# A change to a kernel

A Trainium2 kernel in Tile. Each change is traced through the code before it is run; then its result is given, and at the end why.

## The inputs

From the reference program:

~~~python
D_MODEL = 1024
BATCH = 1
SEQ = 512
DEPTH = 1
CHUNK = 64
Q_BLOCK = 128
EPS = 1e-6
N_BRANCHES = 4
BRANCH_WIDTH = D_MODEL // 4
HEADS = 4
HEAD_DIM = BRANCH_WIDTH // HEADS
D_FF = 4 * D_MODEL
DN_DK = HEAD_DIM
DN_DV = HEAD_DIM
CONV_K = 4
MLA_NOPE = HEAD_DIM
MLA_ROPE = HEAD_DIM // 2
MLA_V = HEAD_DIM
MLA_Q_LORA = D_MODEL // 4
MLA_KV_LORA = D_MODEL // 8
ROPE_THETA = 10000.0
GLA_DK = HEAD_DIM // 2
GLA_DV = HEAD_DIM
GLA_RANK = 16
GLA_TAU = 16.0
FOX_DH = HEAD_DIM
IN_SIZES = (
    HEADS * (2 * DN_DK + DN_DV), HEADS * DN_DV, HEADS, HEADS,
    MLA_Q_LORA, MLA_KV_LORA, MLA_ROPE,
    HEADS * GLA_DK, HEADS * GLA_DK, HEADS * GLA_DV, HEADS * GLA_DV, GLA_RANK,
    HEADS * FOX_DH, HEADS * FOX_DH, HEADS * FOX_DH, HEADS,
)
IN_WIDTH = sum(IN_SIZES)
kernel_name = 'hybrid_gated_parallel_mixer_block'
_drawn_inputs = setup_inputs
def setup_inputs(seed: int = 0) -> dict:
    key = jax.random.key(seed)
    ks = jax.random.split(key, 24)
    L, D, f32 = DEPTH, D_MODEL, jnp.float32
    def nrm(i, shape, scale):
        return jax.random.normal(ks[i], shape, f32) * scale
    def gain(i, shape):
        return 1.0 + 0.1 * jax.random.normal(ks[i], shape, f32)
    conv_width = HEADS * (2 * DN_DK + DN_DV)
    dt = jnp.exp(jax.random.uniform(ks[7], (L, HEADS), f32, math.log(1e-3), math.log(1e-1)))
    return {
        'x': nrm(0, (BATCH, SEQ, D), 1.0),
        'norm_mix_pre': gain(1, (L, D)),
        'norm_mix_post': gain(2, (L, D)),
        'norm_mlp_pre': gain(3, (L, D)),
        'norm_mlp_post': gain(4, (L, D)),
        'w_in': nrm(5, (L, D, IN_WIDTH), D ** -0.5),
        'dn_conv': nrm(8, (L, CONV_K, conv_width), CONV_K ** -0.5),
        'dn_a_log': jnp.log(jax.random.uniform(ks[6], (L, HEADS), f32, 1.0, 16.0)),
        'dn_dt_bias': dt + jnp.log(-jnp.expm1(-dt)),
        'dn_norm': gain(9, (L, DN_DV)),
        'mla_q_norm': gain(10, (L, MLA_Q_LORA)),
        'mla_w_q_up': nrm(11, (L, MLA_Q_LORA, HEADS * (MLA_NOPE + MLA_ROPE)), MLA_Q_LORA ** -0.5),
        'mla_kv_norm': gain(12, (L, MLA_KV_LORA)),
        'mla_w_kv_up': nrm(13, (L, MLA_KV_LORA, HEADS * (MLA_NOPE + MLA_V)), MLA_KV_LORA ** -0.5),
        'gla_w_gate_up': nrm(14, (L, GLA_RANK, HEADS * GLA_DK), GLA_RANK ** -0.5),
        'gla_gate_bias': nrm(15, (L, HEADS * GLA_DK), 0.1),
        'gla_norm': gain(16, (L, GLA_DV)),
        'fox_f_bias': jax.random.uniform(ks[17], (L, HEADS), f32, 1.0, 3.0),
        'w_branch_up': nrm(18, (L, N_BRANCHES, BRANCH_WIDTH, D), BRANCH_WIDTH ** -0.5),
        'w_gate': nrm(19, (L, N_BRANCHES, D, D), D ** -0.5),
        'b_gate': nrm(20, (L, N_BRANCHES, D), 0.1),
        'w_out': nrm(21, (L, D, D), D ** -0.5),
        'w_mlp_in': nrm(22, (L, D, D_FF), D ** -0.5),
        'w_mlp_out': nrm(23, (L, D_FF, D), D_FF ** -0.5),
    }
def setup_inputs(seed=0):
    import zlib
    import numpy as np
    out = dict(_drawn_inputs(seed))
    spreads = {}
    factors = {'mla_q_norm': 4.922,
     'mla_kv_norm': 3.642,
     'gla_gate_bias': 9.902,
     'dn_norm': 3.928,
     'gla_w_gate_up': 4.146,
     'gla_norm': 3.641,
     'fox_f_bias': 24.096}
    for name, (base, spread) in spreads.items():
        noise = np.random.default_rng([zlib.crc32(name.encode()), seed]).standard_normal(out[name].shape)
        drawn = base * np.exp(spread * noise) if base else spread * noise
        out[name] = jnp.asarray(drawn.astype(out[name].dtype))
    for name, factor in factors.items():
        out[name] = (out[name] * factor).astype(out[name].dtype)
    return out
~~~

## The kernel

This version passes the check below. Parts that the changes do not touch are left out, as marked.

~~~python
import math
from contextlib import ExitStack
import concourse.bass as bass
import concourse.tile as tile
from concourse import mybir
from concourse._compat import with_exitstack
F32 = mybir.dt.float32
F32R = mybir.dt.float32r
I32 = mybir.dt.int32
AF = mybir.ActivationFunctionType
ALU = mybir.AluOpType
AX = mybir.AxisListType
PSUM = bass.MemoryType.PSUM
P = 128
D = 1024
S = 512
KD = D // P
NT = S // P
H = 4
C = 64
NCH = S // C
DFF = 4 * D
EPS = 1e-6
NEG = -1.0e30
DN_Q, DN_Z, DN_B, DN_A = 0, 768, 1024, 1028
M_CQ, M_CKV, M_KPE = 1032, 1288, 1416
G_Q, G_K, G_V, G_G, G_LR = 1448, 1576, 1704, 1960, 2216
X_Q, X_K, X_V, X_F = 2232, 2488, 2744, 3000
_CO = {}
# ... lines 30 to 41 stand in the diff
    import numpy as np
    c = np.zeros((P, NCONST), np.float32)
    def put(name, a):
        o, w = _CO[name]
        c[:, o:o + w] = a
    i = np.arange(P)
    s, q = i[:, None], i[None, :]
    same = (s // C) == (q // C)
    put("ident", np.eye(P))
    put("maskA", np.where(same & (q > s), 0.0, NEG))
    put("maskQ", np.where(same & (q >= s), 0.0, NEG))
    put("maskF", np.where(q <= s, 0.0, NEG))
# ... lines 54 to 72 left out
    rowc = np.zeros((P, 4), np.float32)
    rowc[96:100, 0] = -1.0
    rowc[100:104, 0] = 1.0
    rowc[104:108, 0] = -1.0
    rowc[0:4, 1] = -math.log(8.0)
    rowc[:, 2] = EPS
    put("rowc", rowc)
    t = np.arange(S)
    dm = np.zeros((P, S), np.float32)
    dm[:] = (t % C != 0)[None, :]
    dm[96:100] = 1.0
    dm[104:108] = 0.0
    put("dmask", dm)
    inv = 1.0 / (np.float32(10000.0) ** (np.arange(0, 32, 2, dtype=np.float32) / np.float32(32)))
    ang = t.astype(np.float32)[None, :] * inv.astype(np.float32)[:, None]
# ... lines 88 to 113 stand in the diff
    pe, dve, act, pool, sp = nc.tensor, nc.vector, nc.scalar, nc.gpsimd, nc.sync
    dbg = dbg or {}
    def mark(name):
        if "marks" in dbg:
            dbg["marks"].append((int(nc.next_id()), name))
    def dump(name, ap):
        if name in dbg:
            sp.dma_start(out=dbg[name], in_=ap)
    const = ctx.enter_context(tc.tile_pool(name="const", bufs=1))
    wpool = ctx.enter_context(tc.tile_pool(name="wpool", bufs=1))
    big = ctx.enter_context(tc.tile_pool(name="big", bufs=1))
    small = ctx.enter_context(tc.tile_pool(name="small", bufs=1))
    psp = ctx.enter_context(tc.tile_pool(name="psp", bufs=1, space=PSUM))
    def ps_acc():
        return psp.tile([P, 512], F32, name="acc", tag="acc", bufs=3)
    def ps_sm():
        return psp.tile([P, 512], F32, name="sm", tag="sm", bufs=5)
    def big_tile(name, dt):
        return big.tile([P, KD, S], dt, name=name, tag="big", bufs=2)
    def tiny(name, cols=1):
        return small.tile([P, cols], F32, name=name, tag=f"tiny{cols}", bufs=8)
    def split(hi, lo, src, hi_src=None):
        act.copy(out=hi, in_=src)
# ... lines 137 to 143 stand in the diff
    xs = []
    for t in range(NT):
# ... lines 146 to 155 stand in the diff
    pool.dma_start(out=vrow[V_QN:V_QN + 2], in_=vr(I["mla_q_norm"][0]))
    pool.dma_start(out=vrow[V_KN:V_KN + 1], in_=I["mla_kv_norm"])
    pool.dma_start(out=vrow[V_GB:V_GB + 1], in_=I["gla_gate_bias"])
    for e in range(2):
        pool.dma_start(out=vrow[V_DN:V_DN + 1, C * e:C * e + C], in_=I["dn_norm"])
        pool.dma_start(out=vrow[V_GN:V_GN + 1, C * e:C * e + C], in_=I["gla_norm"])
    rowb = const.tile([P, 4], F32, name="rowb")
    pool.memset(rowb, 0.0)
    colv = lambda a: a.rearrange("l h -> h l")
# ... lines 165 to 182 stand in the diff
    vec = lambda r: vecs[:, r:r + 1]
    vecn = lambda r: vneg[:, r:r + 1]
    w_in = I["w_in"][0]
    def raw_tile():
        return wpool.tile([P, 1024], F32, name="raw", tag="raw", bufs=4)
    def raw_cols(w, c0):
        rv = raw_tile().rearrange("p (k c) -> p k c", k=KD)
        sp.dma_start(out=rv, in_=w.rearrange("(k p) c -> p k c", p=P)[:, :, c0:c0 + P])
        return rv
    def w_split(rv):
        hi = wpool.tile([P, 1024], F32R, name="whi", tag="whi", bufs=3)
        lo = wpool.tile([P, 1024], F32R, name="wlo", tag="wlo", bufs=3)
        shape = rv.shape
        n = 1
        for d in shape[1:]:
            n *= d
        if len(shape) == 3:
            hv = hi[:, 0:n].rearrange("p (k c) -> p k c", k=shape[1])
            lv = lo[:, 0:n].rearrange("p (k c) -> p k c", k=shape[1])
        else:
            hv, lv = hi[:, 0:n], lo[:, 0:n]
        split(hv, lv, rv)
        return hv, lv
    def stat_tiles(w, c0, ncol):
        for c in range(c0, c0 + ncol, P):
            yield w_split(raw_cols(w, c))
# ... lines 209 to 212 left out
    def proj(wt, rh, rl, sl=slice(0, S)):
        ps = ps_acc()
        hi, lo = wt
        for k in range(KD):
            mm3(ps[:, sl], hi[:, k], lo[:, k], rh[:, k, sl], rl[:, k, sl], k == 0, k == KD - 1)
        return ps
    hh = big_tile("hh", F32R)
    hl = big_tile("hl", F32R)
# ... lines 221 to 225 left out
    def transpose_norm(src, dh, dl, t, gain_row, scratch):
        ssq = tiny("ssq")
        hb = scratch.tile([P, D], F32, name="hb", tag="hb", bufs=3)
        act.activation(out=hb, in_=src, func=AF.Square, accum_out=ssq)
        r = rms_cols(ssq, D, "rstd")
        dve.tensor_scalar(out=hb, in0=src, scalar1=r, scalar2=None, op0=ALU.mult)
        for g in range(2):
            ps = ps_sm()
            for k in range(4):
                kk = g * 4 + k
                pe.transpose(out=ps[:, k * P:(k + 1) * P], in_=hb[:, kk * P:(kk + 1) * P], identity=ident)
            for k in range(4):
                kk = g * 4 + k
                ts = slice(t * P, (t + 1) * P)
                act.activation(out=dh[:, kk, ts], in_=ps[:, k * P:(k + 1) * P], func=AF.Copy, scale=vec(gain_row + kk))
# ... lines 241 to 274 stand in the diff
            rv = raw_tile().rearrange("p (k c) -> p k c", k=4)
            sp.dma_start(out=rv, in_=w_in.rearrange("(k p) c -> p k c", p=P)[:, 4 * a:4 * a + 4, c0:c0 + 256])
            ws.append(w_split(rv))
        for t in range(NT):
            ps = ps_acc()
            for k in range(KD):
                hi, lo = ws[k // 4]
                ts = slice(t * P, (t + 1) * P)
                mm3(ps[:, 0:256], hh[:, k, ts], hl[:, k, ts], hi[:, k % 4], lo[:, k % 4], k == 0, k == KD - 1)
            act.copy(out=vtok[g][:, t], in_=ps[:, 0:256])
    def silu(dst, src):
        sg = tmp("sg")
        act.activation(out=sg, in_=src, func=AF.Exp, scale=-1.0)
        act.activation(out=sg, in_=sg, func=AF.Ln, bias=1.0)
        act.activation(out=sg, in_=sg, func=AF.Exp, scale=-1.0)
        dve.tensor_tensor(out=dst, in0=src, in1=sg, op=ALU.mult)
    def softplus(dst, z, rows):
        e, l, m = tmp("sp_e")[rows], tmp("sp_l")[rows], tmp("sp_m")[rows]
        act.activation(out=e, in_=z, func=AF.Abs)
        act.activation(out=e, in_=e, func=AF.Exp, scale=-1.0)
        act.activation(out=l, in_=e, func=AF.Ln, bias=1.0)
        dve.tensor_scalar(out=m, in0=e, scalar1=-0.25, scalar2=1.0 / 3.0, op0=ALU.mult, op1=ALU.add)
        dve.tensor_tensor(out=m, in0=m, in1=e, op=ALU.mult)
        dve.scalar_tensor_tensor(out=m, in0=m, scalar=-0.5, in1=e, op0=ALU.add, op1=ALU.mult)
        dve.scalar_tensor_tensor(out=m, in0=m, scalar=1.0, in1=e, op0=ALU.add, op1=ALU.mult)
        dve.tensor_scalar(out=e, in0=e, scalar1=1.0 / 32.0, scalar2=None, op0=ALU.is_lt)
        dve.copy_predicated(out=l, mask=e.bitcast(I32), data=m)
        dve.scalar_tensor_tensor(out=dst, in0=z, scalar=0.0, in1=l, op0=ALU.max, op1=ALU.add)
    mark("dnproj")
    qkvT = []
    for m, wt in enumerate(stat_tiles(w_in, DN_Q, 768)):
        ps = proj(wt, hh, hl)
        y = tmp("conv")
        dve.tensor_scalar(out=y, in0=ps, scalar1=vec(V_CONV + 18 + m), scalar2=None, op0=ALU.mult)
        for j in range(3):
            sh = 3 - j
            dve.scalar_tensor_tensor(out=y[:, sh:], in0=ps[:, 0:S - sh], scalar=vec(V_CONV + 6 * j + m),
                                     in1=y[:, sh:], op0=ALU.mult, op1=ALU.add)
        o = slot("qkvT", "qkvT", 6)
        silu(o, y)
        qkvT.append(o)
    mark("misc")
    mraw = raw_tile().rearrange("p (k c) -> p k c", k=KD)
    pool.memset(mraw, 0.0)
    wv = w_in.rearrange("(k p) c -> p k c", p=P)
    for dst, src, n in ((0, M_KPE, 32), (32, M_KPE + 16, 16), (48, M_KPE, 16), (64, G_LR, 16),
                        (96, X_F, 4), (100, DN_A, 4), (104, DN_B, 4)):
# ... lines 322 to 341 stand in the diff
                      in0=gch[:, :, C - 1:C].broadcast_to([32, NCH, C]), in1=gch, op=ALU.subtract)
    ps = ps_sm()
    for m in range(4):
        sq = tmp("sq")
        act.activation(out=sq, in_=qkvT[m], func=AF.Square)
        pe.matmul(out=ps[0:32], lhsT=cv("ind", 32 * m, 32 * m + 32), rhs=sq, start=m == 0, stop=m == 3)
    act.activation(out=RF[0:32], in_=ps[0:32], func=AF.Ln, bias=eps_col[0:32])
    dve.tensor_scalar(out=RF[0:32], in0=RF[0:32], scalar1=-0.5,
                      scalar2=cst[0:32, _CO["rowc"][0] + 1:_CO["rowc"][0] + 2], op0=ALU.mult, op1=ALU.add)
    act.copy(out=RS[0:32], in_=RF[0:32])
    dve.tensor_tensor(out=RS[32:64], in0=RF[0:32], in1=RS[0:32].bitcast(F32), op=ALU.subtract)
    act.copy(out=RS[R9], in_=RF[R9])
    dve.tensor_tensor(out=RS[64:96], in0=RF[R9], in1=RS[R9].bitcast(F32), op=ALU.subtract)
    dump("RF", RF)
    mark("cols")
    cols = br.tile([P, NT, 16], F32, name="cols")
    ps = ps_sm()
    for j in range(NT):
        pe.matmul(out=ps[:, 16 * j:16 * j + 16], lhsT=RF[:, j * P:(j + 1) * P], rhs=cv("selcol"),
                  start=j == 0, stop=j == NT - 1, skip_group_check=True)
    pv = ps[:, 0:16 * NT].rearrange("p (j c) -> p j c", c=16)
    dve.tensor_copy(out=cols[:, :, 0:4], in_=pv[:, :, 0:4])
    act.activation(out=cols[:, :, 4:16], in_=pv[:, :, 4:16], func=AF.Exp)
# ... lines 365 to 378 stand in the diff
            dve.scalar_tensor_tensor(out=w_[:, js], in0=ps[:, js], scalar=cols[:, j, h:h + 1], in1=cv(mask),
                                     op0=ALU.add, op1=ALU.add)
        act.activation(out=w_, in_=w_, func=AF.Exp)
        p, r = h // 2, slice(C * (h % 2), C * (h % 2) + C)
        ps2 = ps_sm()
        for j in range(NT):
            js = slice(j * P, (j + 1) * P)
            pe.matmul(out=ps2[:, js], lhsT=qkvT[2 + p][r, js], rhs=qkvT[rhs_i + p][r, js], start=j == 0,
                      stop=j == NT - 1, skip_group_check=True)
        dve.tensor_tensor(out=dst, in0=ps2, in1=w_, op=ALU.mult)
    dram = ctx.enter_context(tc.tile_pool(name="dram", bufs=1, space=bass.MemoryType.DRAM))
    d_a = dram.tile([8, 16, 16, 16], F32, name="d_a")
    d_x = dram.tile([2, 8, 16, 16, 16], F32, name="d_x")
    QK = []
    ATs = br.tile([P, H * NT, P], F32, name="ATs")
    XD = [br.tile([P, H * NT, P], F32, name=f"XD{z}") for z in range(2)]
    for z in range(2):
        pool.memset(XD[z], 0.0)
# ... lines 397 to 403 stand in the diff
    mark("inv16")
    zat = tmp("zat").rearrange("p (z s c) -> p z s c", z=2, s=16)
    za, zt = zat[:, 0], zat[:, 1]
    zx = tmp("zx").rearrange("p (z s c) -> p z s c", z=2, s=16)
    sp.dma_start(out=za, in_=d_a.rearrange("b g s c -> (b g) s c"))
    z0 = zx[:, 0]
    dve.memset(z0, 0.0)
    dve.memset(z0.rearrange("p s c -> p (s c)")[:, 0:256:17], 1.0)
    for c in range(15, 0, -1):
        w_ = 16 - c
        dve.tensor_tensor(out=zt[:, 0:c, 0:w_], in0=za[:, 0:c, c:c + 1].broadcast_to([P, c, w_]),
                          in1=z0[:, c:c + 1, c:16].broadcast_to([P, c, w_]), op=ALU.mult)
        dve.tensor_tensor(out=z0[:, 0:c, c:16], in0=z0[:, 0:c, c:16], in1=zt[:, 0:c, 0:w_], op=ALU.subtract)
    dve.tensor_copy(out=zx[:, 1], in_=z0.rearrange("p s c -> p c s"))
    sp.dma_start(out=d_x.rearrange("z b g s c -> (b g) z (s c)"), in_=zx.rearrange("p z s c -> p z (s c)"))
    for z in (1, 0):
        for b in range(8):
            bs = slice(16 * b, 16 * b + 16)
            sp.dma_start(out=XD[z][bs, :, bs], in_=d_x[z, b].rearrange("g s c -> s g c"))
# ... lines 423 to 436 stand in the diff
    kbg, vb = qkvT[2:4], qkvT[4:6]
    ktl = [slot("ktl", "ktl", 2) for _ in range(2)]
    for src, outs in ((kbg, ((kbg, 4), (ktl, 12))), (vb, ((vb, 8),))):
        for p in range(2):
            ps = ps_sm()
            for j in range(NT):
                pe.transpose(out=ps[:, j * P:(j + 1) * P], in_=src[p][:, j * P:(j + 1) * P], identity=ident)
            for lst, c0 in outs:
                dve.tensor_tensor(
                    out=lst[p].rearrange("p (j e c) -> p j e c", j=NT, e=2),
                    in0=ps.rearrange("p (j e c) -> p j e c", j=NT, e=2),
                    in1=cols[:, :, c0 + 2 * p:c0 + 2 * p + 2].unsqueeze(3).broadcast_to([P, NT, 2, C]),
                    op=ALU.mult)
    mark("horner")
    wT = []
    for h in range(H):
        x16, y = flat(XD[0], h), flat(XD[1], h)
        ps = ps_sm()
# ... lines 455 to 470 left out
        ps = ps_sm()
# ... lines 472 to 476 left out
        act.copy(out=vb[p].rearrange("p (j e c) -> p j e c", j=NT, e=2)[:, :, e],
                 in_=ps[:, 0:256].rearrange("p (j c) -> p j c", c=C))
        ps = ps_sm()
# ... lines 480 to 484 left out
        act.copy(out=wT[p][C * e:C * e + C], in_=ps[C * e:C * e + C])
    mark("recur")
    u = vb
    oT = qd
# ... lines 489 to 493 left out
    for n in range(NCH):
# ... lines 495 to 510 left out
        if n < NCH - 1:
# ... lines 512 to 515 left out
            for e in range(2):
                es = slice(C * e, C * e + C)
                for p in range(2):
                    dve.scalar_tensor_tensor(out=nxt[es, p, es], in0=cur[es, p, es], scalar=cd[es, p, n:n + 1],
                                             in1=psk[es, p * P + C * e:p * P + C * e + C], op0=ALU.mult, op1=ALU.add)
        if o == 1:
            js = slice(j * P, (j + 1) * P)
            for h in range(H):
                p, e = h // 2, h % 2
                pe.matmul(out=pso[C * e:C * e + C, p * P:(p + 1) * P], lhsT=u[p][:, j * P + C * e:j * P + C * e + C],
                          rhs=QK[h][:, js], start=False, stop=h == 3, skip_group_check=True)
            for p in range(2):
                act.copy(out=oT[p][:, js], in_=pso[:, p * P:(p + 1) * P])
    def gate_proj(bi, zc0):
        for p, wt in enumerate(stat_tiles(w_in, zc0, 256)):
            psz = proj(wt, hh, hl)
            z = tmp("zb")
            act.copy(out=z, in_=psz)
            silu(brT[bi][:, p], z)
    def head_norm(bi, gain_row, oT):
        for p in range(2):
            sq = tmp("sq")
            act.activation(out=sq, in_=oT[p], func=AF.Square)
            ps = ps_sm()
            pe.matmul(out=ps, lhsT=cv("bd64"), rhs=sq, start=True, stop=True)
            act.activation(out=sq, in_=ps, func=AF.Ln, scale=1.0 / C, bias=eps_col)
            act.activation(out=sq, in_=sq, func=AF.Exp, scale=-0.5)
# ... lines 543 to 550 stand in the diff
            n = (j + 1) * P
            pts = []
            for e in range(2):
                ps = ps_sm()
                pe.matmul(out=ps[:, 0:n], lhsT=qT[e][0:rows, j * P:n], rhs=kT[e][0:rows, 0:n], start=True, stop=True)
                dve.tensor_tensor(out=ps[:, j * P:n], in0=ps[:, j * P:n], in1=mask, op=ALU.add)
                mx = tiny("mx")
                dve.tensor_reduce(out=mx, in_=ps[:, 0:n], axis=AX.X, op=ALU.max, negate=True)
                if scale != 1.0:
                    dve.tensor_scalar(out=mx, in0=mx, scalar1=scale, scalar2=None, op0=ALU.mult)
                pr = ap.tile([P, S], F32, name="prob", tag="prob", bufs=3)
                sm = tiny("rowsum")
                act.activation(out=pr[:, 0:n], in_=ps[:, 0:n], func=AF.Exp, bias=mx, scale=scale, accum_out=sm)
                dve.reciprocal(out=sm, in_=sm)
                dve.tensor_scalar(out=pr[:, 0:n], in0=pr[:, 0:n], scalar1=sm, scalar2=None, op0=ALU.mult)
                pst = ps_sm()
                for k in range(j + 1):
                    pe.transpose(out=pst[:, k * P:(k + 1) * P], in_=pr[:, k * P:(k + 1) * P], identity=ident)
                pt = ap.tile([P, S], F32, name="probT", tag="probT", bufs=4)
                act.copy(out=pt[:, 0:n], in_=pst[:, 0:n])
                pts.append(pt)
            psb = ps_sm()
            for e in range(2):
                for k in range(j + 1):
# ... lines 575 to 608 stand in the diff
    gB = gt_("gB")
    for n in range(NCH):
        cs = slice(C * n, C * n + C)
        dve.tensor_tensor_scan(out=gB[:, cs], data0=cv("ones", 0, C), data1=gz[:, cs], initial=0.0,
                               op0=ALU.mult, op1=ALU.add)
# ... lines 614 to 635 stand in the diff
        pe.transpose(out=ps[:, j * P:(j + 1) * P], in_=gt[:, j * P:(j + 1) * P], identity=ident)
    act.copy(out=ktg, in_=ps)
    at = []
    for h in range(H):
        hs = slice(32 * h, 32 * h + 32)
        a_ = gt_(f"gat{h}")
        pool.memset(a_, 0.0)
        ps = ps_sm()
        for j in range(NT):
            js = slice(j * P, (j + 1) * P)
            pe.matmul(out=ps[:, js], lhsT=k_in[hs, js], rhs=q_in[hs, js], start=j == 0, stop=j == NT - 1,
                      skip_group_check=True, tile_position=(32 * h, 0))
        dve.copy_predicated(out=a_.rearrange("p (j c) -> p j c", c=P),
                            mask=cv("inc").bitcast(I32).unsqueeze(1).broadcast_to([P, NT, P]),
# ... lines 650 to 653 left out
    for i in range(2):
        Sg.append(gp.tile([P, 256], F32, name=f"Sg{i}"))
    for n in range(NCH):
# ... lines 657 to 665 left out
        if n > 0:
            sm_ = gp.tile([P, 256], F32, name="Smask", tag="Smask", bufs=1)
            pool.tensor_tensor(out=sm_, in0=cur, in1=cv("bd32"), op=ALU.mult)
            for p in range(2):
                pe.matmul(out=pso[:, p * P + C * o:p * P + C * o + C], lhsT=sm_[:, p * P:(p + 1) * P],
                          rhs=q_in[:, C * n:C * n + C], start=False, stop=o == 1 and p == 1, skip_group_check=True)
        if n < NCH - 1:
            psk = ps_sm()
            pe.matmul(out=psk[:, 0:256], lhsT=ktg[rs, j * P:(j + 1) * P], rhs=vtok[0][rs, j], start=True, stop=True)
            if n == 0:
                dve.tensor_copy(out=nxt, in_=psk[:, 0:256])
            else:
                dve.scalar_tensor_tensor(out=nxt, in0=cur, scalar=cdg[:, n:n + 1], in1=psk[:, 0:256],
                                         op0=ALU.mult, op1=ALU.add)
# ... lines 680 to 696 stand in the diff
    for k in range(2):
        pool.tensor_copy(out=wq[:, k, 0:256].rearrange("p (h c) -> p h c", c=C), in_=wqv[:, k, :, 0:64])
        pool.tensor_copy(out=wq[:, k, 256:384].rearrange("p (h c) -> p h c", c=32), in_=wqv[:, k, :, 64:96])
        rot = wq[:, k, 384:512].rearrange("p (h c) -> p h c", c=32)
        pool.tensor_copy(out=rot[:, :, 0:16], in_=wqv[:, k, :, 80:96])
# ... lines 702 to 725 stand in the diff
        ps = ps_sm()
        for k in range(2):
            pe.matmul(out=ps, lhsT=wq[:, k, c0:c0 + P], rhs=cq[k], start=k == 0, stop=k == 1)
        return ps
    for p in range(2):
        ps = q_up(P * p)
        for e in range(2):
# ... lines 733 to 747 stand in the diff
        for e in range(2):
            act.copy(out=mk[2 * p + e][0:C], in_=ps[C * e:C * e + C])
    vm = mp_.tile([P, NT, 256], F32, name="vm")
    for t in range(NT):
        ps = ps_sm()
        pe.matmul(out=ps[:, 0:256], lhsT=ckv[:, t * P:(t + 1) * P], rhs=wkv[:, 1], start=True, stop=True)
        act.copy(out=vm[:, t], in_=ps[:, 0:256])
# ... lines 755 to 761 stand in the diff
    mpool = ctx.enter_context(tc.tile_pool(name="mpool", bufs=1, side="right"))
    def m_tile(name, dt):
        return mpool.tile([P, KD, S], dt, name=name, tag="mbig", bufs=2)
    mh = m_tile("mh", F32R)
    ml = m_tile("ml", F32R)
    upst = ExitStack()
    upool = upst.enter_context(tc.tile_pool(name="upool", bufs=1, side="right"))
    brh = [upool.tile([P, 2, S], F32R, name=f"brh{i}") for i in range(4)]
    brl = [upool.tile([P, 2, S], F32R, name=f"brl{i}") for i in range(4)]
    for i in range(4):
        for p in range(2):
            split(brh[i][:, p], brl[i][:, p], brT[i][:, p])
    for mp in range(KD):
        gts = {}
        for i in range(4):
# ... lines 777 to 783 stand in the diff
                gts[i, a] = g
        for a in range(1):
            m = mp
            rv = raw_tile().rearrange("p (k c) -> p k c", k=KD)
            sp.dma_start(out=rv, in_=I["w_branch_up"][0].rearrange("i (k p) c -> p (i k) c", p=P)[:, :, P * m:P * m + P])
            hi, lo = w_split(rv)
# ... lines 790 to 812 left out
    def rows_split(w, k, n):
        outs = []
# ... lines 815 to 820 left out
        ps = [[ps_acc() if 2 * t + c < 3 else ps_sm() for c in range(2)] for t in range(NT)]
# ... lines 822 to 861 left out
    for m, wt in enumerate(stat_tiles(I["w_mlp_in"][0], 0, DFF)):
# ... lines 863 to 865 left out
        ps = proj(wt, h2h, h2l)
        dst = u2[-1][:, m % 8]
# ... lines 868 to 878 left out
    def fin2(t, ps):
        post_norm(ps, gpost2, x1[:, t], x1[:, t])
        sp.dma_start(out=out[0, t * P:(t + 1) * P, :], in_=x1[:, t])
    rowproj(I["w_mlp_out"][0], DFF // P, u_split, fin2)
_INS = ['x', 'norm_mix_pre', 'norm_mix_post', 'norm_mlp_pre', 'norm_mlp_post', 'w_in', 'dn_conv', 'dn_a_log',
        'dn_dt_bias', 'dn_norm', 'mla_q_norm', 'mla_w_q_up', 'mla_kv_norm', 'mla_w_kv_up', 'gla_w_gate_up',
        'gla_gate_bias', 'gla_norm', 'fox_f_bias', 'w_branch_up', 'w_gate', 'b_gate', 'w_out', 'w_mlp_in', 'w_mlp_out']
_OUTS = [((1, 512, 1024), 'float32')]
def kernel(**inputs):
    import numpy as _np
    import concourse.bacc as _bacc
    import concourse.tile as _tile
    from concourse import mybir as _mybir
# ... lines 892 to 900 stand in the diff
    for i, (shape, dtype) in enumerate(_OUTS):
        dt = _mybir.dt.from_np(_np.dtype(dtype))
        outs.append(nc.dram_tensor(f"out_{i}_dram", shape, dt, kind="ExternalOutput").ap())
    with _tile.TileContext(nc) as tc:
        hybrid_mixer_kernel(tc, aps, outs[0])
    r = _run(nc, [arrays], core_ids=[0])
    got = tuple(r.results[0][f"out_{i}_dram"] for i in range(len(_OUTS)))
    return got[0]
~~~

## The check

Each version is built for the chip and then run in the instruction-level simulator with its race detector on. The run must end, and the outputs must be finite and agree with the reference within bounds. A version can fail by a data race, a semaphore race, a deadlock, NaN or inf, wrong values, a read of memory that it has not written, or a refusal by the build. The simulator fills memory that was never written with NaN and refuses most reads of bytes that still belong to an earlier tile. Tile gives a tile its slot at its first write; tiles of one tag take their slots in the order in which the code first writes them, while other ready work may be reordered; a deadlock over slots is found when the kernel is built.

## Change 1, to the kernel above

~~~diff
--- before.py
+++ after.py
@@ -30,12 +30,11 @@
 _n = 0
 for _name, _w in (("ident", 128), ("maskA", 128), ("maskQ", 128), ("maskF", 128), ("maskM", 128),
                   ("off16", 128), ("bd64", 128), ("ones", 128), ("inc", 128), ("bd32", 256), ("ind", 128),
-                  ("selcol", 16), ("rowc", 4), ("dmask", 512), ("cos", 512), ("sin", 512)):
+                  ("selcol", 16), ("selrow", 16), ("rowc", 4), ("dmask", 512), ("cos", 512), ("sin", 512)):
     _CO[_name] = (_n, _w)
     _n += _w
 NCONST = _n
-_SO = {"selA": 0, "selQ": 512, "selP": 1024, "selG": 1280}
-NSEL = 1536
+NKEEP = _CO["dmask"][0]
 V_CONV, V_PRE, V_MLP, V_BG, V_QN, V_KN, V_GB, V_DN, V_GN = 0, 24, 32, 40, 72, 74, 75, 76, 77
 NVEC = 78
 def constants():
@@ -88,26 +87,17 @@
     cs, sn = np.cos(ang), np.sin(ang)
     put("cos", np.tile(np.concatenate([cs, cs], 0), (4, 1)))
     put("sin", np.tile(np.concatenate([-sn, sn], 0), (4, 1)))
-    sel = np.zeros((P, NSEL), np.float32)
+    sel = np.zeros((P, 16), np.float32)
     for h in range(H):
-        a = slice(_SO["selA"] + P * h, _SO["selA"] + P * h + P)
-        b = slice(_SO["selQ"] + P * h, _SO["selQ"] + P * h + P)
         for base in (0, 32):
-            sel[base + 4 + h, a] = 1.0
-            sel[base + h, b] = 1.0
+            sel[base + 4 + h, h] = 1.0
+            sel[base + h, 4 + h] = 1.0
+            sel[base + h, 8 + h] = 1.0
         for base in (64, 96):
-            sel[base + 4 + h, a] = 1.0
-            sel[base + 8 + h, a] = 1.0
-            sel[base + 4 + h, b] = 1.0
-        p, e = h // 2, h % 2
-        a = slice(_SO["selP"] + P * p + C * e, _SO["selP"] + P * p + C * e + C)
-        b = slice(_SO["selG"] + P * p + C * e, _SO["selG"] + P * p + C * e + C)
-        for base in (0, 32):
-            sel[base + h, a] = 1.0
-        for base in (64, 96):
-            sel[base + 4 + h, a] = 1.0
-            sel[base + 4 + h, b] = 1.0
-    return c, sel
+            sel[base + 4 + h, [h, 4 + h, 8 + h, 12 + h]] = 1.0
+            sel[base + 8 + h, h] = 1.0
+    put("selrow", sel)
+    return c
 @with_exitstack
 def hybrid_mixer_kernel(ctx, tc, I, out, dbg=None):
     nc = tc.nc
@@ -137,7 +127,7 @@
         dve.tensor_tensor(out=lo, in0=src, in1=hi.bitcast(F32), op=ALU.subtract)
     act.preload_act_table_set("natural_log_exp_and_others")
     x_in = I["x"][0]
-    cst = const.tile([P, NCONST], F32, name="cst")
+    cst = const.tile([P, NKEEP], F32, name="cst")
     act.dma_start(out=cst[:, 0:128], in_=I["cst"][:, 0:128])
     pre = ExitStack()
     xpool = pre.enter_context(tc.tile_pool(name="xpool", bufs=1))
@@ -146,10 +136,12 @@
         x_t = xpool.tile([P, D], F32, name="x_t", tag="x_t", bufs=4)
         sp.dma_start(out=x_t, in_=x_in[t * P:(t + 1) * P, :])
         xs.append(x_t)
+    vpre = xpool.tile([P, P], F32, name="vpre")
     vrow = xpool.tile([P, P], F32, name="vrow")
+    pool.memset(vpre, 0.0)
     pool.memset(vrow, 0.0)
     vr = lambda a: a.rearrange("(r c) -> r c", c=P)
-    pool.dma_start(out=vrow[V_PRE:V_PRE + 8], in_=vr(I["norm_mix_pre"][0]))
+    act.dma_start(out=vpre[0:8], in_=vr(I["norm_mix_pre"][0]))
     pool.dma_start(out=vrow[V_CONV:V_CONV + 24], in_=I["dn_conv"][0].rearrange("j (m c) -> (j m) c", c=P))
     pool.dma_start(out=vrow[V_MLP:V_MLP + 8], in_=vr(I["norm_mlp_pre"][0]))
     pool.dma_start(out=vrow[V_BG:V_BG + 32], in_=I["b_gate"][0].rearrange("i (m c) -> (i m) c", c=P))
@@ -165,18 +157,24 @@
     pool.dma_start(out=rowb[96:100, 0:1], in_=colv(I["fox_f_bias"]), allow_slow_non_contiguous=True)
     pool.dma_start(out=rowb[100:104, 0:1], in_=colv(I["dn_dt_bias"]), allow_slow_non_contiguous=True)
     pool.dma_start(out=rowb[100:104, 1:2], in_=colv(I["dn_a_log"]), allow_slow_non_contiguous=True)
-    pool.dma_start(out=cst[:, 128:], in_=I["cst"][:, 128:])
+    pool.dma_start(out=cst[:, 128:], in_=I["cst"][:, 128:NKEEP])
     def cv(name, lo=0, hi=None):
         o, w = _CO[name]
         return cst[:, o + lo:o + (w if hi is None else hi)]
     ident = cv("ident")
     eps_col = cst[:, _CO["rowc"][0] + 2:_CO["rowc"][0] + 3]
     vecs = const.tile([P, P], F32, name="vecs")
+    pool.memset(vecs, 0.0)
     vneg = const.tile([P, P], F32, name="vneg")
+    def load_pre():
+        ps = ps_sm()
+        pe.transpose(out=ps[:, 0:P], in_=vpre, identity=ident)
+        dve.tensor_copy(out=vecs[:, V_PRE:V_PRE + 8], in_=ps[:, 0:8])
     def load_vecs():
         ps = ps_sm()
         pe.transpose(out=ps[:, 0:P], in_=vrow, identity=ident)
-        dve.tensor_copy(out=vecs, in_=ps[:, 0:P])
+        dve.tensor_copy(out=vecs[:, 0:V_PRE], in_=ps[:, 0:V_PRE])
+        dve.tensor_copy(out=vecs[:, V_MLP:], in_=ps[:, V_MLP:P])
         dve.tensor_scalar(out=vneg, in0=vecs, scalar1=-1.0, scalar2=None, op0=ALU.mult)
         act.activation(out=rowb[96:128, 2:3], in_=rowb[96:128, 1:2], func=AF.Exp)
         dve.tensor_scalar(out=rowb[96:128, 2:3], in0=rowb[96:128, 2:3], scalar1=-1.0, scalar2=None, op0=ALU.mult)
@@ -241,34 +239,37 @@
                 dve.scalar_tensor_tensor(out=dl[:, kk, ts], in0=ps[:, k * P:(k + 1) * P], scalar=vec(gain_row + kk),
                                          in1=dh[:, kk, ts].bitcast(F32), op0=ALU.mult, op1=ALU.subtract)
     mark("xnorm")
-    load_vecs()
+    load_pre()
     for t in range(NT):
         transpose_norm(xs[t], hh, hl, t, V_PRE, xpool)
+    load_vecs()
     dump("hh", hh.bitcast(F32))
     pre.close()
     ph1 = ExitStack()
     keep = ph1.enter_context(tc.tile_pool(name="keep", bufs=1))
     def tmp(name):
         return keep.tile([P, S], F32, name=name, tag="tmp", bufs=4)
+    prj = ExitStack()
+    prp = prj.enter_context(tc.tile_pool(name="prp", bufs=1))
+    def kslot(name, tag=None, bufs=1, dt=F32):
+        return prp.tile([P, S], dt, name=name, tag=tag or name, bufs=bufs)
     brT = [keep.tile([P, 2, S], F32, name=f"brT{i}") for i in range(4)]
-    pelr = keep.tile([P, S], F32, name="pelr")
-    kpe_r, lrT = pelr[0:32], pelr
-    fox = ExitStack()
-    fp = fox.enter_context(tc.tile_pool(name="fox", bufs=1, side="right"))
+    pelr = kslot("pelr")
     scr = ExitStack()
     br = scr.enter_context(tc.tile_pool(name="br", bufs=1))
     def slot(name, tag, bufs, dt=F32):
         return br.tile([P, S], dt, name=name, tag=tag, bufs=bufs)
-    sel = [slot("sel", "rows", 5, F32R) for _ in range(3)]
-    for i in range(3):
-        selraw = tmp("selraw")
-        pool.dma_start(out=selraw, in_=I["sel"][:, S * i:S * i + S])
-        act.copy(out=sel[i], in_=selraw)
-    def sl_sel(name, i):
-        o = _SO[name] + P * i
-        return sel[o // S][:, o % S:o % S + P]
+    def selector(kind, i):
+        o = _CO["selrow"][0] + 4 * kind
+        w = br.tile([P, P], F32R, name="selt", tag="selt", bufs=2)
+        if kind < 2:
+            act.copy(out=w, in_=cst[:, o + i:o + i + 1].broadcast_to([P, P]))
+        else:
+            act.copy(out=w.rearrange("p (e c) -> p e c", e=2),
+                     in_=cst[:, o + 2 * i:o + 2 * i + 2].unsqueeze(2).broadcast_to([P, 2, C]))
+        return w
     mark("vtok")
-    vtok = [keep.tile([P, NT, 256], F32, name="gv"), fp.tile([P, NT, 256], F32, name="xv")]
+    vtok = [prp.tile([P, NT, 256], F32, name=n) for n in ("gv", "xv")]
     for g, c0 in enumerate((G_V, X_V)):
         ws = []
         for a in range(2):
@@ -322,20 +323,18 @@
         pool.dma_start(out=mraw[:, :, dst:dst + n], in_=wv[:, :, src:src + n])
     misc = proj(w_split(mraw), hh, hl)
     mark("rows")
-    RF = slot("RF", "rows", 5)
-    RS = slot("RS", "rows", 5, F32R)
+    RF = slot("RF", "rows", 2)
+    RS = slot("RS", "rows", 2, F32R)
     R9 = slice(96, 128)
     zrow = tmp("zrow")[R9]
     dve.tensor_scalar(out=zrow, in0=misc[R9], scalar1=rowb[R9, 0:1],
                       scalar2=cst[R9, _CO["rowc"][0]:_CO["rowc"][0] + 1], op0=ALU.add, op1=ALU.mult)
-    kpe_t = tmp("kpe_t")[0:32]
-    dve.tensor_tensor(out=kpe_r, in0=misc[0:32], in1=cv("cos")[0:32], op=ALU.mult)
-    dve.tensor_tensor(out=kpe_t, in0=misc[32:64], in1=cv("sin")[32:64], op=ALU.mult)
-    dve.tensor_tensor(out=kpe_r, in0=kpe_r, in1=kpe_t, op=ALU.add)
-    act.copy(out=lrT[64:96], in_=misc[64:96])
+    act.copy(out=pelr[0:96], in_=misc[0:96])
+    dmask = tmp("dmask")
+    pool.dma_start(out=dmask, in_=I["cst"][:, _CO["dmask"][0]:_CO["dmask"][0] + S])
     softplus(zrow, zrow, R9)
     dve.tensor_scalar(out=zrow, in0=zrow, scalar1=rowb[R9, 2:3], scalar2=None, op0=ALU.mult)
-    dve.tensor_tensor_scan(out=RF[R9], data0=cv("dmask")[R9], data1=zrow, initial=0.0, op0=ALU.mult, op1=ALU.add)
+    dve.tensor_tensor_scan(out=RF[R9], data0=dmask[R9], data1=zrow, initial=0.0, op0=ALU.mult, op1=ALU.add)
     dve.memset(RF[64:96], 0.0)
     gch = RF[R9].rearrange("p (n c) -> p n c", c=C)
     dve.tensor_tensor(out=RF[32:64].rearrange("p (n c) -> p n c", c=C),
@@ -365,14 +364,14 @@
     cd = br.tile([P, 2, NCH], F32, name="cd")
     ps = ps_sm()
     for p in range(2):
-        pe.matmul(out=ps[:, NCH * p:NCH * p + NCH], lhsT=sl_sel("selG", p),
+        pe.matmul(out=ps[:, NCH * p:NCH * p + NCH], lhsT=selector(3, p),
                   rhs=RS.rearrange("r (n c) -> r n c", c=C)[:, :, C - 1], start=p == 0, stop=p == 1,
                   skip_group_check=True)
     act.activation(out=cd.rearrange("p a n -> p (a n)"), in_=ps[:, 0:2 * NCH], func=AF.Exp)
     mark("decayA")
-    def decay_mat(selname, h, mask, rhs_i, dst):
-        ps = ps_sm()
-        pe.matmul(out=ps, lhsT=sl_sel(selname, h), rhs=RS, start=True, stop=True)
+    def decay_mat(kind, h, mask, rhs_i, dst):
+        ps = ps_sm()
+        pe.matmul(out=ps, lhsT=selector(kind, h), rhs=RS, start=True, stop=True)
         w_ = tmp("dec")
         for j in range(NT):
             js = slice(j * P, (j + 1) * P)
@@ -397,7 +396,7 @@
     flat = lambda a, h: a[:, NT * h:NT * h + NT].rearrange("p j c -> p (j c)")
     AT = [flat(ATs, h) for h in range(H)]
     for h in range(H):
-        decay_mat("selA", h, "maskA", 2, AT[h])
+        decay_mat(0, h, "maskA", 2, AT[h])
     for b in range(8):
         bs = slice(16 * b, 16 * b + 16)
         sp.dma_start(out=d_a[b].rearrange("g s c -> s g c"), in_=ATs[bs, :, bs])
@@ -423,14 +422,14 @@
     mark("decayQ")
     for h in range(H):
         QK.append(slot("QK", "QK", 4))
-        decay_mat("selQ", h, "maskQ", 0, QK[h])
+        decay_mat(1, h, "maskQ", 0, QK[h])
         av = AT[h].rearrange("p (j c) -> p j c", c=P)
         pool.tensor_tensor(out=av, in0=av, in1=cv("off16").unsqueeze(1).broadcast_to([P, NT, P]), op=ALU.mult)
     mark("qd/tok")
     qd = qkvT[0:2]
     for p in range(2):
         ps = ps_sm()
-        pe.matmul(out=ps, lhsT=sl_sel("selP", p), rhs=RS, start=True, stop=True)
+        pe.matmul(out=ps, lhsT=selector(2, p), rhs=RS, start=True, stop=True)
         e_ = tmp("dec")
         act.activation(out=e_, in_=ps, func=AF.Exp)
         dve.tensor_tensor(out=qd[p], in0=qkvT[p], in1=e_, op=ALU.mult)
@@ -543,8 +542,37 @@
             dve.scalar_tensor_tensor(out=sq, in0=oT[p], scalar=vec(gain_row), in1=sq, op0=ALU.mult, op1=ALU.mult)
             dve.tensor_tensor(out=brT[bi][:, p], in0=brT[bi][:, p], in1=sq, op=ALU.mult)
     mark("dnnorm")
+    head_norm(0, V_DN, oT)
+    mark("proj")
     gate_proj(0, DN_Z)
-    head_norm(0, V_DN, oT)
+    negf = tmp("negf")
+    dve.tensor_scalar(out=negf[R9], in0=RF[R9], scalar1=-1.0, scalar2=None, op0=ALU.mult)
+    fq = [kslot(f"fq{h}") for h in range(H)]
+    fk = [kslot(f"fk{h}") for h in range(H)]
+    for h in range(H):
+        pool.memset(fq[h][64:96], 1.0)
+        pool.memset(fk[h][64:96], 1.0)
+        pool.dma_start(out=fq[h][64:65], in_=RF[96 + h:97 + h])
+        pool.dma_start(out=fk[h][65:66], in_=negf[96 + h:97 + h])
+    scr.close()
+    for p in range(2):
+        for c0, dst, sc in ((X_Q, fq, 0.125), (X_K, fk, 1.0)):
+            ps = proj(w_split(raw_cols(w_in, c0 + P * p)), hh, hl)
+            for e in range(2):
+                act.activation(out=dst[2 * p + e][0:C], in_=ps[C * e:C * e + C], func=AF.Copy, scale=sc)
+    gqk = []
+    for wt in stat_tiles(w_in, G_Q, 256):
+        ps = proj(wt, hh, hl)
+        gqk.append(kslot("gqk", "gqk", 2))
+        act.copy(out=gqk[-1], in_=ps)
+    lat = []
+    for wt in stat_tiles(w_in, M_CQ, 384):
+        ps = proj(wt, hh, hl)
+        lat.append(kslot("lat", "lat", 3))
+        act.copy(out=lat[-1], in_=ps)
+    gate_proj(2, G_G)
+    ph1b = ExitStack()
+    fp = ph1b.enter_context(tc.tile_pool(name="ph1b", bufs=1))
     mark("fox")
     def attention(ap, p, qT, kT, rows, scale, mask, vt, bi):
         for j in range(NT):
@@ -575,34 +603,17 @@
                     pe.matmul(out=psb[C * e:C * e + C, 0:P], lhsT=vt(k, 2 * p + e), rhs=pts[e][:, k * P:(k + 1) * P],
                               start=k == 0, stop=k == j)
             act.copy(out=brT[bi][:, p, j * P:n], in_=psb[:, 0:P])
-    negf = tmp("negf")
-    dve.tensor_scalar(out=negf[R9], in0=RF[R9], scalar1=-1.0, scalar2=None, op0=ALU.mult)
     for p in range(2):
-        fq = [fp.tile([P, S], F32, name="aq", tag="aq", bufs=2) for _ in range(2)]
-        fk = [fp.tile([P, S], F32, name="ak", tag="ak", bufs=2) for _ in range(2)]
-        for e in range(2):
-            h = 2 * p + e
-            pool.memset(fq[e][64:96], 1.0)
-            pool.memset(fk[e][64:96], 1.0)
-            sp.dma_start(out=fq[e][64:65], in_=RF[96 + h:97 + h])
-            sp.dma_start(out=fk[e][65:66], in_=negf[96 + h:97 + h])
-        for c0, dst, sc in ((X_Q, fq, 0.125), (X_K, fk, 1.0)):
-            ps = proj(w_split(raw_cols(w_in, c0 + P * p)), hh, hl)
-            for e in range(2):
-                act.activation(out=dst[e][0:C], in_=ps[C * e:C * e + C], func=AF.Copy, scale=sc)
-        attention(fp, p, fq, fk, 66, 1.0, cv("maskF"), lambda k, h: vtok[1][:, k, C * h:C * h + C], 3)
-    fox.close()
-    scr.close()
+        attention(fp, p, fq[2 * p:2 * p + 2], fk[2 * p:2 * p + 2], 66, 1.0, cv("maskF"), lambda k, h: vtok[1][:, k, C * h:C * h + C], 3)
     mark("gla")
-    gla = ExitStack()
-    gp = gla.enter_context(tc.tile_pool(name="gla", bufs=1, side="right"))
+    gp = fp
     def gt_(name):
         return gp.tile([P, S], F32, name=name)
     gup = gp.tile([P, P], F32, name="gup")
     pool.memset(gup[64:96], 0.0)
     act.dma_start(out=gup[64:80], in_=I["gla_w_gate_up"][0])
     ps = ps_sm()
-    pe.matmul(out=ps, lhsT=gup[64:96], rhs=lrT[64:96], start=True, stop=True)
+    pe.matmul(out=ps, lhsT=gup[64:96], rhs=pelr[64:96], start=True, stop=True)
     gz = gt_("gz")
     dve.tensor_scalar(out=gz, in0=ps, scalar1=vec(V_GB), scalar2=-1.0, op0=ALU.add, op1=ALU.mult)
     softplus(gz, gz, slice(0, P))
@@ -614,22 +625,18 @@
     gBv = gB.rearrange("p (n c) -> p n c", c=C)
     cdg = gp.tile([P, NCH], F32, name="cdg")
     act.activation(out=cdg, in_=gBv[:, :, C - 1], func=AF.Exp, scale=-1.0 / 16)
-    (gq_w, gk_w) = list(stat_tiles(w_in, G_Q, 256))
-    ps = proj(gq_w, hh, hl)
     gi = tmp("gi")
     act.activation(out=gi, in_=gB, func=AF.Exp, scale=-1.0 / 16)
-    q_in = gt_("q_in")
-    dve.scalar_tensor_tensor(out=q_in, in0=ps, scalar=32.0 ** -0.5, in1=gi, op0=ALU.mult, op1=ALU.mult)
-    ps = proj(gk_w, hh, hl)
-    ge = tmp("gi")
-    act.activation(out=ge, in_=gB, func=AF.Exp, scale=1.0 / 16)
-    k_in = gt_("k_in")
-    dve.tensor_tensor(out=k_in, in0=ps, in1=ge, op=ALU.mult)
+    q_in, k_in = gqk
+    dve.scalar_tensor_tensor(out=q_in, in0=q_in, scalar=32.0 ** -0.5, in1=gi, op0=ALU.mult, op1=ALU.mult)
     gt = gz
     dve.tensor_tensor(out=gt.rearrange("p (n c) -> p n c", c=C), in0=gBv,
                       in1=gBv[:, :, C - 1:C].broadcast_to([P, NCH, C]), op=ALU.subtract)
     act.activation(out=gt, in_=gt, func=AF.Exp, scale=1.0 / 16)
-    dve.tensor_tensor(out=gt, in0=ps, in1=gt, op=ALU.mult)
+    dve.tensor_tensor(out=gt, in0=k_in, in1=gt, op=ALU.mult)
+    ge = tmp("gi")
+    act.activation(out=ge, in_=gB, func=AF.Exp, scale=1.0 / 16)
+    dve.tensor_tensor(out=k_in, in0=k_in, in1=ge, op=ALU.mult)
     ktg = gB
     ps = ps_sm()
     for j in range(NT):
@@ -680,17 +687,21 @@
         if o == 1:
             for p in range(2):
                 act.copy(out=oG[p][:, j * P:(j + 1) * P], in_=pso[:, p * P:(p + 1) * P])
-    gate_proj(2, G_G)
     head_norm(2, V_GN, oG)
-    gla.close()
     mark("mla")
-    mla = ExitStack()
-    mp_ = mla.enter_context(tc.tile_pool(name="mla", bufs=1))
+    mp_ = fp
     def mt_(name, tag=None, bufs=1):
         return mp_.tile([P, S], F32, name=name, tag=tag or name, bufs=bufs)
-    wqr = mp_.tile([P, 2, 384], F32, name="wqr")
+    cs_raw = raw_tile()
+    pool.dma_start(out=cs_raw, in_=I["cst"][:, _CO["cos"][0]:_CO["cos"][0] + 2 * S])
+    cs_sn = [cs_raw[:, 0:S], cs_raw[:, S:2 * S]]
+    kpe_r, kpe_t = pelr[0:32], tmp("kpe_t")[0:32]
+    dve.tensor_tensor(out=kpe_r, in0=pelr[0:32], in1=cs_sn[0][0:32], op=ALU.mult)
+    dve.tensor_tensor(out=kpe_t, in0=pelr[32:64], in1=cs_sn[1][32:64], op=ALU.mult)
+    dve.tensor_tensor(out=kpe_r, in0=kpe_r, in1=kpe_t, op=ALU.add)
+    wqr = raw_tile()[:, 0:768].rearrange("p (k c) -> p k c", k=2)
     act.dma_start(out=wqr, in_=I["mla_w_q_up"][0].rearrange("(k p) c -> p k c", p=P))
-    wkvr = mt_("wkvr")
+    wkvr = raw_tile()[:, 0:512]
     act.dma_start(out=wkvr, in_=I["mla_w_kv_up"][0])
     wq = mp_.tile([P, 2, 512], F32, name="wq")
     wqv = wqr.rearrange("p k (h c) -> p k h c", c=96)
@@ -702,24 +713,20 @@
         pool.tensor_copy(out=rot[:, :, 16:32], in_=wqv[:, k, :, 64:80])
     wkv = mp_.tile([P, 2, 256], F32, name="wkv")
     pool.tensor_copy(out=wkv.rearrange("p t (h c) -> p t h c", c=C), in_=wkvr.rearrange("p (h t c) -> p t h c", t=2, c=C))
-    def latent(c0, n, gain_row):
-        outs = []
+    def latent(outs, gain_row):
+        n = len(outs)
         ps2 = ps_sm()
-        for m, wt in enumerate(stat_tiles(w_in, c0, n * P)):
-            ps = proj(wt, hh, hl)
-            c_ = mt_("lat", "lat", 3)
-            act.copy(out=c_, in_=ps)
+        for m in range(n):
             sq = tmp("sq")
-            act.activation(out=sq, in_=c_, func=AF.Square)
+            act.activation(out=sq, in_=outs[m], func=AF.Square)
             pe.matmul(out=ps2, lhsT=cv("ones"), rhs=sq, start=m == 0, stop=m == n - 1)
-            outs.append(c_)
         rs_ = tmp("dec")
         act.activation(out=rs_, in_=ps2, func=AF.Ln, scale=1.0 / (n * P), bias=eps_col)
         act.activation(out=rs_, in_=rs_, func=AF.Exp, scale=-0.5)
         for m in range(n):
             dve.scalar_tensor_tensor(out=outs[m], in0=outs[m], scalar=vec(gain_row + m), in1=rs_, op0=ALU.mult, op1=ALU.mult)
         return outs
-    cq = latent(M_CQ, 2, V_QN)
+    cq = latent(lat[0:2], V_QN)
     mq = [mt_(f"mq{h}") for h in range(H)]
     mk = [mt_(f"mk{h}") for h in range(H)]
     def q_up(c0):
@@ -733,15 +740,15 @@
             act.copy(out=mq[2 * p + e][0:C], in_=ps[C * e:C * e + C])
     pe_c = tmp("dec")
     ps = q_up(256)
-    dve.tensor_tensor(out=pe_c, in0=ps, in1=cv("cos"), op=ALU.mult)
+    dve.tensor_tensor(out=pe_c, in0=ps, in1=cs_sn[0], op=ALU.mult)
     pe_s = tmp("dec")
     ps = q_up(384)
-    dve.tensor_tensor(out=pe_s, in0=ps, in1=cv("sin"), op=ALU.mult)
+    dve.tensor_tensor(out=pe_s, in0=ps, in1=cs_sn[1], op=ALU.mult)
     for h in range(H):
         hs = slice(32 * h, 32 * h + 32)
         dve.tensor_tensor(out=mq[h][64:96], in0=pe_c[hs], in1=pe_s[hs], op=ALU.add)
         act.copy(out=mk[h][64:96], in_=kpe_r)
-    ckv = latent(M_CKV, 1, V_KN)[0]
+    ckv = latent(lat[2:3], V_KN)[0]
     for p in range(2):
         ps = ps_sm()
         pe.matmul(out=ps, lhsT=wkv[:, 0, P * p:P * p + P], rhs=ckv, start=True, stop=True)
@@ -755,7 +762,8 @@
     for p in range(2):
         attention(mp_, p, mq[2 * p:2 * p + 2], mk[2 * p:2 * p + 2], 96, 96.0 ** -0.5, cv("maskM"),
                   lambda k, h: vm[:, k, C * h:C * h + C], 1)
-    mla.close()
+    ph1b.close()
+    prj.close()
     for i in range(4):
         dump(f"brh{i}", brT[i])
     mark("merge")
@@ -777,7 +785,7 @@
             for a in range(1):
                 m = mp
                 ps = proj(w_split(raw_cols(I["w_gate"][0, i], P * m)), hh, hl)
-                g = upool.tile([P, S], F32, name="gate", tag="gate", bufs=9)
+                g = (keep if mp == 0 else upool).tile([P, S], F32, name="gate", tag="gate", bufs=4 if mp == 0 else 8)
                 act.activation(out=g, in_=ps, func=AF.Exp, scale=-1.0, bias=vecn(V_BG + 8 * i + m))
                 act.activation(out=g, in_=g, func=AF.Ln, bias=1.0)
                 act.activation(out=g, in_=g, func=AF.Exp, scale=-1.0)
@@ -892,9 +900,9 @@
     from concourse.bass_utils import run_bass_kernel_spmd as _run
     nc = _bacc.Bacc("TRN2", target_bir_lowering=False, num_devices=1)
     arrays, aps = {}, {}
-    cst, sel = constants()
-    for name in _INS + ["cst", "sel"]:
-        a = cst if name == "cst" else sel if name == "sel" else _np.ascontiguousarray(inputs[name])
+    cst = constants()
+    for name in _INS + ["cst"]:
+        a = cst if name == "cst" else _np.ascontiguousarray(inputs[name])
         arrays[f"in_{name}_dram"] = a
         aps[name] = nc.dram_tensor(f"in_{name}_dram", a.shape, _mybir.dt.from_np(a.dtype), kind="ExternalInput").ap()
     outs = []
~~~

### Trace

1. The diff, in order.
 - Constants: `_CO` gains `selrow`; `_SO` and `NSEL` go; `NKEEP = _CO["dmask"][0]`; the 0/1 selectors shrink to 16 columns.
 - `cst` becomes [P, NKEEP]; its second DMA stops at NKEEP.
 - `vpre` is new in `xpool`, loaded on the ACT queue; `load_pre` runs first and `load_vecs` moves after the norms.
 - `prp` pool is new (`pelr`, `gv`, `xv`, later `fq`/`fk`, `gqk`, `lat`); the right-side `fox` pool goes; `selector()` fills tag `selt`, bufs 2.
 - Rows: tag `rows` 5 to 2; raw `misc[0:96]` goes to `pelr`; `dmask = tmp("dmask")` is loaded by DMA; the `kpe_t` block moves to the mla part.
 - `cd`, decay matrices and qd use `selector(kind, i)`.
 - The fox, gla and mla projections are pulled forward; `br` closes earlier; `ph1b` replaces the fox/gla/mla pools.
 - mla: `cs_raw`, `wqr`, `wkvr` take tag `raw`; `latent` takes ready tiles.
 - Merge: `gate` in `keep` for mp 0 (bufs 4), otherwise `upool` (bufs 8).
 - Host: the `sel` input goes.

2. Constant offsets. Nine 128-wide entries give 1152; `bd32` ends at 1408, `ind` at 1536, `selcol` at 1552, `selrow` at 1568, `rowc` at 1572. So NKEEP = 1572 and `dmask` starts at 1572, `cos` at 2084, `sin` at 2596. Are `dmask`, `cos` or `sin` still read through `cv`? The printed uses are replaced by `dmask[R9]`, `cs_sn[0]` and `cs_sn[1]`; the DMA of `2 * S` columns from `cos` covers both tables. Closed for the printed lines.

3. Selector contents. Column h (kind 0) has rows 4+h and 36+h, 68+h and 100+h, 72+h and 104+h: the old selA. Column 4+h has rows h, 32+h, 68+h, 100+h: selQ. Column 8+h has the same rows as the old selP; 12+h has only 68+h and 100+h: selG. For kind 3, p = 1, the source is columns 14 and 15, each broadcast over 64, as `p (e c)` requires. `act.copy` reads SBUF with a zero step and writes F32R in SBUF, then the matmul reads it. Each `selt` is consumed by one matmul, which needs no later `selt`, so bufs 2 cannot deadlock by itself. Closed.

4. `vecs`. `load_pre` writes columns 24:32 from `vpre`; rows 0:8 come from the DMA and the rest from `pool.memset(vpre, 0.0)`. Do the norms read any other column? `vec(gain_row + kk)` with V_PRE = 24 and kk 0..7 reads 24..31. `load_vecs` then writes 0:24 and 32:128, so `vneg` reads a full tile. `vrow` is still in `xpool`, because `pre.close()` comes after `load_vecs()`. Closed.

5. The rows part, tag by tag. `tmp` is unchanged: `keep.tile([P, S], F32, name=name, tag="tmp", bufs=4)`. Every call takes a whole slot, even where the code keeps only `[R9]`. The first writes after the deltanet projection tiles are, in code order:
 - `zrow`: `dve.tensor_scalar(out=zrow, in0=misc[R9], ...)`.
 - `dmask`: `pool.dma_start(out=dmask, ...)`.
 - inside `softplus(zrow, zrow, R9)`: `e` by `act.activation(out=e, in_=z, func=AF.Abs)`, `l` by the `Ln` activation, `m` by `dve.tensor_scalar(out=m, in0=e, ...)`.
 The earlier `conv` and `sg` tiles end with `silu(o, y)` and depend on nothing here, so their slots do free up. With the four slots free, `zrow`, `dmask`, `e`, `l` take all of them.

6. Question: which of the four can free before `m` is first written?
 - `e` is read later by `dve.tensor_scalar(out=e, in0=e, ..., op0=ALU.is_lt)` and as the mask of `copy_predicated`. Before those come the multiplies `in1=e` whose output is `m`.
 - `l` is the output of `dve.copy_predicated(out=l, ..., data=m)` and the `in1` of the last line, both after `m`.
 - `zrow` is `z` in the last line, `dve.scalar_tensor_tensor(out=dst, in0=z, ..., in1=l, ...)`, then is scaled and read by the scan as `data1=zrow`.
 - `dmask` is read only by that scan, `data0=dmask[R9], data1=zrow`, which needs the finished softplus, hence `m`.
 None frees before `m` exists; `m` cannot be written until one frees. That is a cycle of one tag with five live tiles in four slots.

7. Could the order of first writes avoid it? If `dmask` were filled after `m`, it would still need a fifth slot only after `e`, `l` or `m` is released, and that would work. But the writes of one tag keep their code order, and the `dma_start` into `dmask` stands before `softplus`. So `dmask` takes its slot before `e`, `l` and `m`. The reorder does not rescue it.

8. Did the version before hold the same number? There the tiles were `zrow`, `kpe_t`, `e`, `l`, `m`, but `kpe_t` was last read by `dve.tensor_tensor(out=kpe_r, in0=kpe_r, in1=kpe_t, op=ALU.add)`, before `softplus` and independent of it. Its slot could pass to `m`. The scan read its mask from `cv("dmask")` in `cst`, with no `tmp` slot. So the old peak was four, and the new long-lived `dmask` makes five.

9. Space. Known new tiles: `cst` 6304, `rowb` 32, `vecs` and `vneg` 1024, `wpool` 40960, `big` 32768, `tiny1` 256, `keep` (tmp 8192, brT 16384, gate 8192) 32768, `prp` (pelr 2048, gv/xv 8192, fq/fk 16384, gqk 4096, lat 6144) 36864. That is 150976. The printed `br` tiles add 54592: 205568. Against about 208 KiB, by the Trainium skill's SBUF page, about 7,300 B remain for tiles whose lines are left out (such as `wT` and the state). The old figure for the same phase was 1088 B lower. The `ph1b` phase, with `oG` taken as two fresh tiles, sums to about 211936, also under. The left-out lines could move these, so a space refusal is possible but not shown.

10. Remaining places. `fq`/`fk` get ones in rows 64:96, then RF at 64 and negf at 65, then rows 0:64 from the projection; 66 rows are read, all written. The DMAs read RF before `scr.close()`. `q_in, k_in = gqk`: `gt` reads `k_in` before `k_in` is multiplied by `ge`, as the raw projection requires. `pelr[64:96]` feeds the gup matmul and is not overwritten by the later `kpe_r` write to rows 0:32. `cs_raw`, `wqr` and `wkvr` hold three of four `raw` slots, and no projection inside mla needs more. `gate`: four tiles for mp 0 in four slots of `keep`, which the printed lines leave open there. All of these close.

11. Weighing. The selectors, vectors and moved projections check out. A tight SBUF total is possible trouble without proof. The `tmp` cycle in the rows part is certain on every schedule: `m` waits for a slot held by `zrow`, `dmask`, `e` or `l`, and each of those is released only after `m` is used. The forecast is a deadlock over slots, found when the kernel is built.

Verdict before the run: it deadlocks (chance of passing: 4 in 100).

### Result

The version deadlocked.

~~~text
DeadlockException: Deadlock detected!
Tile selt_861 (needed by I-862, InstTensorCopy from kernel.py::266) is waiting for a slot of tag 'selt' (without tag= or offset=, a tile's tag is its name) of pool 'br' (bufs=2); all of that tag's slots are held by selt_844, selt_847.
Tile sp_m_800 (needed by I-804, InstTensorScalarPtr from kernel.py::297) is waiting for a slot of tag 'tmp' of pool 'keep' (bufs=4); all of that tag's slots are held by dmask_796, sp_e_798, sp_l_799, zrow_793.
Tile acc_1837 (needed by I-1838, InstMatmult from kernel.py::208) is waiting for a slot of tag 'acc' (without tag= or offset=, a tile's tag is its name) of pool 'psp' (bufs=3); all of that tag's slots are held by acc_1399, acc_1437, acc_1799.
Tile raw_2908 (needed by I-2909, InstDMACopy from kernel.py::188) is waiting for a slot of tag 'raw' (without tag= or offset=, a tile's tag is its name) of pool 'wpool' (bufs=4); all of that tag's slots are held by raw_2351, raw_2357, raw_2359, raw_2873.
Tile whi_2875 (needed by I-2877, InstTensorCopy from kernel.py::126) is waiting for a slot of tag 'whi' (without tag= or offset=, a tile's tag is its name) of pool 'wpool' (bufs=3); all of that tag's slots are held by whi_1833, whi_2805, whi_2840.
If the tiles on a line above must be live at the same time, raise bufs= for their tag or give some of them another tag.
  line 912, in kernel: with _tile.TileContext(nc) as tc:
~~~

## Trying a fix

Step 6 found it: sp_m_800 waits on tag 'tmp' (bufs=4), held by dmask_796, sp_e_798, sp_l_799 and zrow_793. The mask needs a slot outside 'tmp'; 'raw' costs no space. Separately, head_norm(0) now multiplies unwritten brT[0], which gate_proj(0) then overwrites; their order must return.

~~~diff
--- before.py
+++ after.py
@@ -331,5 +331,5 @@
                       scalar2=cst[R9, _CO["rowc"][0]:_CO["rowc"][0] + 1], op0=ALU.add, op1=ALU.mult)
     act.copy(out=pelr[0:96], in_=misc[0:96])
-    dmask = tmp("dmask")
+    dmask = raw_tile()[:, 0:S]
     pool.dma_start(out=dmask, in_=I["cst"][:, _CO["dmask"][0]:_CO["dmask"][0] + S])
     softplus(zrow, zrow, R9)
@@ -543,7 +543,7 @@
             dve.tensor_tensor(out=brT[bi][:, p], in0=brT[bi][:, p], in1=sq, op=ALU.mult)
     mark("dnnorm")
-    head_norm(0, V_DN, oT)
     mark("proj")
     gate_proj(0, DN_Z)
+    head_norm(0, V_DN, oT)
     negf = tmp("negf")
     dve.tensor_scalar(out=negf[R9], in0=RF[R9], scalar1=-1.0, scalar2=None, op0=ALU.mult)
~~~

Four 'tmp' tiles remain live through softplus, so sp_m_800 gets a slot. The mask holds one of four 'raw' slots only until the scan, which needs no later raw tile, and no bytes are added. brT[0] is written by silu before its multiply. The remaining risk is a later fault that the deadlock hid, in a left-out line. That is smaller than the two faults closed. Chance of passing: 83 in 100.

The patched version passed the check.

The build now finishes and the values agree, so both hunks together cure the deadlock and the unwritten read; neither was tested alone, and the patched version was not run on a chip. The `raw` tile adds no bytes, but until the scan the mask takes a slot that weight loads could use. The selectors, early projections and smaller `cst` stay; the new place of `head_norm` and the mask's slot in `tmp` are given up. Another place to mend would be `zrow`, the other long-lived `tmp` tile.

## Why change 1 failed

A tile of a full tag must wait for a release, by `tag="tmp", bufs=4` and the message. Before the change, `kpe_t` had readers independent of softplus, and the scan read its mask from `cst`, so no fifth `tmp` tile had to stay live until softplus was done.

The second fault has its own rule: an operand that a `dve` instruction reads must be written before it is read. `gate_proj` writes `brT[bi]` and `head_norm` multiplies it in place; the order of the two calls protected that before the change.

On a chip. The build stops while the instructions are being ordered, so no program exists and nothing reaches a chip.

The trace in hindsight. Steps 5 to 8 decided it, and the message names the same four holders and the same waiter. The message also lists waits on `selt`, `acc`, `raw` and `whi`. The patch leaves the `bufs` of those tags as they were and the build finishes, so they were not faults of their own. The matmuls that use the `selt` tiles read `RS`, for example, which needs the scan.

Step 11 is false where it says "The selectors, vectors and moved projections check out". Change 1 moved `head_norm(0, V_DN, oT)` before `gate_proj(0, DN_Z)`, a pair that step 10 never tested. The build stopped before that fault could show, and no run met it alone; the patched version restores the order.

The sums in step 9 recount correctly: 205568, 1088 and 211936. Its space doubt rests on left-out lines. The patched version was built with the same tiles, less a `tmp` request and with no new bytes, so space was no fault.

To carry over. When a table moves from a constant tile into a rotating tag, count which tiles of that tag stay live up to its last reader, including those taken inside helpers called in between. When two calls that share a buffer are reordered, check which one writes the bytes that the other reads.
